# A change to a kernel

A Trainium2 kernel in Tile for eight cores. Each change is traced through the code before it is run; then its result is given, and at the end why.

## The inputs

From the reference program:

~~~python
D_MODEL = 1024
BATCH = 1
SEQ = 1024
DEPTH = 1
D_MIX = D_MODEL
D_LRU = D_MIX // 2
LRU_BLOCKS = 8
LRU_BLOCK = D_LRU // LRU_BLOCKS
LRU_C = 8.0
CONV_W = 4
CONV_LEFT = 2
N_ATT_HEADS = 4
D_ATT = D_MIX - D_LRU
HEAD_DV = D_ATT // N_ATT_HEADS
HEAD_DK = HEAD_DV // 2
QK_W = N_ATT_HEADS * 2 * HEAD_DK
D_IN_PROJ = 2 * D_LRU + 2 * QK_W + D_ATT
SPLITS = [D_LRU, 2 * D_LRU, 2 * D_LRU + QK_W, 2 * D_LRU + 2 * QK_W]
N_BUCKETS = 32
MAX_DISTANCE = 128
Q_BLOCK = 128
N_EXPERTS = 16
EC_FACTOR = 2
D_FF_EXPERT = D_MODEL
EPS = 1e-6
kernel_name = 'hybrid_rglru_diffattn_ecmoe_block'
_drawn_inputs = setup_float32
def setup_float32(seed: int = 0) -> dict:
    key = jax.random.key(0)
    ks = jax.random.split(key, 26)
    f32 = jnp.float32
    def nrm(k, shape, fan_in):
        return jax.random.normal(k, shape, f32) * (fan_in ** -0.5)
    def gain(k, shape):
        return 1.0 + 0.02 * jax.random.normal(k, shape, f32)
    a0 = jax.random.uniform(ks[12], (DEPTH, 2, D_LRU), f32, minval=0.9, maxval=0.999)
    return {
        'x': jax.random.normal(ks[0], (BATCH, SEQ, D_MODEL), f32),
        'c': jax.random.normal(ks[1], (BATCH, D_MODEL), f32),
        'w_mod': nrm(ks[2], (DEPTH, D_MODEL, 6 * D_MODEL), D_MODEL),
        'b_mod': 0.02 * jax.random.normal(ks[3], (DEPTH, 6 * D_MODEL), f32),
        'g_norm1': gain(ks[4], (DEPTH, D_MODEL)),
        'w_in': nrm(ks[5], (DEPTH, D_MODEL, D_IN_PROJ), D_MODEL),
        'conv_w': nrm(ks[6], (DEPTH, CONV_W, 1, D_LRU), CONV_W),
        'conv_b': 0.02 * jax.random.normal(ks[7], (DEPTH, D_LRU), f32),
        'lru_w_a': nrm(ks[8], (DEPTH, 2, LRU_BLOCKS, LRU_BLOCK, LRU_BLOCK), LRU_BLOCK),
        'lru_b_a': 0.1 * jax.random.normal(ks[9], (DEPTH, 2, D_LRU), f32),
        'lru_w_x': nrm(ks[10], (DEPTH, 2, LRU_BLOCKS, LRU_BLOCK, LRU_BLOCK), LRU_BLOCK),
        'lru_b_x': 0.1 * jax.random.normal(ks[11], (DEPTH, 2, D_LRU), f32),
        'lru_lambda': jnp.log(a0) - jnp.log1p(-a0),
        'g_q': gain(ks[13], (DEPTH, HEAD_DK)),
        'g_k': gain(ks[14], (DEPTH, HEAD_DK)),
        'lambda_qk': 0.1 * jax.random.normal(ks[15], (DEPTH, 4, HEAD_DK), f32),
        'g_attn_out': gain(ks[16], (DEPTH, HEAD_DV)),
        'rel_bias': 0.5 * jax.random.normal(ks[17], (N_BUCKETS, N_ATT_HEADS), f32),
        'w_out': nrm(ks[18], (DEPTH, D_MIX, D_MODEL), D_MIX),
        'g_norm2': gain(ks[19], (DEPTH, D_MODEL)),
        'w_router': nrm(ks[20], (DEPTH, D_MODEL, N_EXPERTS), D_MODEL),
        'w1': nrm(ks[21], (DEPTH, N_EXPERTS, D_MODEL, D_FF_EXPERT), D_MODEL),
        'w3': nrm(ks[22], (DEPTH, N_EXPERTS, D_MODEL, D_FF_EXPERT), D_MODEL),
        'w2': nrm(ks[23], (DEPTH, N_EXPERTS, D_FF_EXPERT, D_MODEL), D_FF_EXPERT),
    }
def setup_float32(seed=0):
    import zlib
    import numpy as np
    out = dict(_drawn_inputs(seed))
    spreads = {}
    factors = {'g_norm1': 2.941,
     'lru_b_a': 3.843,
     'g_q': 8.0,
     'g_k': 8.0,
     'lambda_qk': 5.942,
     'g_attn_out': 8.0,
     'rel_bias': 5.747,
     'g_norm2': 4.684}
    for name, (base, spread) in spreads.items():
        noise = np.random.default_rng([zlib.crc32(name.encode()), seed]).standard_normal(out[name].shape)
        drawn = base * np.exp(spread * noise) if base else spread * noise
        out[name] = jnp.asarray(drawn.astype(out[name].dtype))
    for name, factor in factors.items():
        out[name] = (out[name] * factor).astype(out[name].dtype)
    return out
def setup_inputs():
    return {k: jnp.asarray(v).astype(jnp.bfloat16) for k, v in setup_float32(0).items()}
~~~

## The kernel

This version passes the check below. Parts that the changes do not touch are left out, as marked.

~~~python
import math
import numpy as np
import concourse.bass as bass
import concourse.tile as tile
from concourse import mybir
from concourse.libnrt import PhysicalAddress
from concourse.replica_groups import get_dma_mask_from_physical, logical_to_physical_core_id
F32 = mybir.dt.float32
BF = mybir.dt.bfloat16
F16 = mybir.dt.float16
FR = mybir.dt.float32r
ALU = mybir.AluOpType
ACTF = mybir.ActivationFunctionType
AX = mybir.AxisListType
G8 = [list(range(8))]
A2A = "R p S f -> S p R f"
AG = "R p f -> S p R f"
EPS = 1e-6
THRESH = [0, 1, 2, 3, 4, 5, 6, 7, 8, 12, 16, 23, 32, 46, 64, 91]
SW = 2048
ACTJ = (3, 4, 5, 6)
GRID = float(2**23)
# ... lines 23 to 40 left out
def _bucket_onehot():
    oh = np.zeros((32, SW), np.float32)
    for i in range(SW):
        rel = i - 1023
        n = abs(rel)
        b = sum(1 for t in THRESH[1:] if n >= t)
        oh[b + (16 if rel > 0 else 0), i] = 1.0
    return oh
def kernel(tc: tile.TileContext, ins: dict, outs: list) -> None:
    nc = tc.nc
    V, S, T, PL, SP = nc.vector, nc.scalar, nc.tensor, nc.gpsimd, nc.sync
# ... lines 52 to 70 left out
    trid = nc.inline_tensor(np.tile(trih, (1, 4)).astype(bf), name="c_tri")
# ... lines 72 to 78 left out
    iotad = nc.inline_tensor(np.tile(np.arange(1024, dtype=np.float16), (128, 1)), name="c_iota")
# ... lines 80 to 84 left out
    def stream():
        cnt[0] += 1
        return f"s{cnt[0]}"
    with tc.tile_pool(name="sb", bufs=1) as pool, tc.tile_pool(
        name="ps", bufs=1, space=bass.MemoryType.PSUM
    ) as pp, tc.tile_pool(name="dr", bufs=1, space=bass.MemoryType.DRAM) as dp:
        live = []
        DEF = {"P": (0, 8), "A": (0, 1), "B": (2, 4), "C": (1, 3), "C3": (3, 3), "A2": (5, 8), "C2": (5, 8)}
        LIFE = {
# ... lines 94 to 111 left out
            **{f"fin{h}": (8, 8) for h in range(4)}, "Y0": (6, 8), "Y1": (6, 8), **{f"OB{h}": (6.7, 8) for h in range(4)},
            "CW": (0, 2), "xl0": (5, 5), "xl1": (5, 5), "xh0": (5, 5), "xh1": (5, 5), "sqx0": (5, 5), "sqx1": (5, 5), "sqx2": (5, 5), "sqx3": (5, 5), "yaT0": (4, 4), "yaT1": (4, 4), "yan0": (4, 4), "yan1": (4, 4), "on0": (4, 4), "on1": (4, 4), "od0": (4, 4), "od1": (4, 4), "wmod": (0, 0), "xo": (0, 0), "xr": (0, 0), "hT32a": (0, 0), "hT32b": (0, 0), **{f"ot{t}": (8, 8) for t in range(8)}, "WA": (0, 2), "WX": (0, 2), "xm0": (4, 6), "xm1": (4, 6), "xm2": (4, 6), "xm3": (4, 6), "oht": (0, 1),
        }
        def mk(region, name, shape, dt, parts=128):
            n = 1
            for d in shape:
                n *= d
            size = (n * mybir.dt.size(dt) + 31) // 32 * 32
            a, b = LIFE.get(name, DEF.get(region))
            off = 0
            for o, e in sorted((o, e) for o, e, x, y in live if x <= b and a <= y):
                if off + size <= o:
                    break
                off = max(off, e)
            assert off + size <= 207 * 1024, (name, off + size)
            live.append((off, off + size, a, b))
            return pool.tile([parts, *shape], dt, name=name, offset=off)
        pc = [0]
        def ps2(shape, dt=F32, parts=128):
            pc[0] += 1
            return pp.tile([parts, *shape], dt, name=f"pb{pc[0]}", tag="b2", bufs=2)
        def ps1(shape, dt=F32, parts=128):
            pc[0] += 1
            return pp.tile([parts, *shape], dt, name=f"pa{pc[0]}", tag="b1", bufs=4)
        def spin(n, alloc=None):
            d = (alloc or ps1)([512])
            for _ in range(n):
                T.matmul(d[:], pkb[:, 0, :], pkb[:].rearrange("p a b -> p (a b)"), start=True, stop=True)
        def a2a(dst, src, pattern=A2A, kind="rearrange"):
            with tc.collective(replica_groups=G8, shared_outs=[dst], sems=1, stream=stream()) as cc:
                inc = cc.remote_dma_broadcast_einops(dst, src, remote_sem=cc.sems[0], **{kind: pattern})
                cc.wait_inc(cc.sems[0], inc, acquire=[dst])
        def ag(dst, src):
            a2a(dst, src, AG, "repeat")
# ... lines 146 to 168 left out
        WA = mk("P", "WA", [128], BF)
        WX = mk("P", "WX", [128], BF)
# ... lines 171 to 180 left out
        def load_wi(c, h, trig=None):
            if trig is not None:
                PL.tensor_copy(Wi[c][h][:, 0, 0:1], trig)
            SP.dma_start(Wi[c][h][:], win[:, 4 * h : 4 * h + 4, c * 512 : (c + 1) * 512])
        oht = mk("C", "oht", [SW], BF, parts=32)
# ... lines 186 to 189 left out
        identh = mk("P", "identh", [128], F16)
        gat = mk("P", "gat", [128], BF)
        gn2 = mk("P", "gn2", [8], BF)
        wrt = mk("P", "wrt", [8, 16], BF)
# ... lines 194 to 197 left out
        for e in range(2):
            for nm in ("w1", "w3", "w2"):
                for i in range(4):
                    LIFE[f"{nm}_{e}_{i}"] = (3 if len(worder) < 7 else 4 if len(worder) < 14 else 6, 7 if e else 6.5)
                    worder.append((nm, e, i))
        def fetch(n, trig):
            for _ in range(n):
                nm, e, i = worder.pop(0)
                t = mk("P", f"{nm}_{e}_{i}", [2, 1024], BF)
                PL.tensor_copy(t[:, 0, 0:1], trig)
                SP.dma_start(t[:], ins[nm][0, e].rearrange("(k p) n -> p k n", p=128)[:, 2 * i : 2 * i + 2, :])
                wpiece[nm, e, i] = t
# ... lines 210 to 212 left out
        V.memset(onesb[:], 1.0)
        mh = mk("P", "mh", [8], F32)
        V.memset(mh[:], -0.5)
        c16 = mk("P", "c16", [1], F32)
        V.memset(c16[:], 1.0 / 16)
# ... lines 218 to 222 left out
        cf = mk("P", "cf", [8], F32)
        S.activation(cf[:], cT[:], ACTF.Tanh, scale=0.5)
        V.scalar_tensor_tensor(cf[:], cf[:], 1.0, cT[:], ALU.add, ALU.mult)
        V.tensor_scalar(cf[:], cf[:], 0.5, None, ALU.mult)
        chl = mk("P", "chl", [8, 2], BF)
        V.tensor_copy(chl[:, :, 0], cf[:])
        V.tensor_tensor(chl[:, :, 1], cf[:], chl[:, :, 0], ALU.subtract)
        lam_init = 0.8 - 0.6 * math.exp(-0.3 * 0)
        e1 = mk("P", "e1", [1], F32)
        e2 = mk("P", "e2", [1], F32)
# ... lines 233 to 236 left out
        def lambdas():
            V.tensor_tensor(lp[:], lqk[:, 0:4:2, :], lqk[:, 1:4:2, :], ALU.mult)
            V.tensor_reduce(ls[:], lp[:], AX.X, ALU.add)
            S.activation(ls[:], ls[:], ACTF.Exp)
            S.activation(e1[:], lmt[:], ACTF.Abs)
            S.activation(e1[:], e1[:], ACTF.Exp, scale=-1.0)
            S.activation(e1[:], e1[:], ACTF.Ln, bias=1.0)
            V.tensor_scalar(e2[:], lmt[:], 0.0, None, ALU.min)
            V.tensor_tensor(nlam[:], ls[:, 1:2], ls[:, 0:1], ALU.subtract)
            V.tensor_scalar(nlam[:], nlam[:], -lam_init, None, ALU.add)
            V.tensor_tensor(e2[:], e2[:], e1[:], ALU.subtract)
            V.tensor_scalar(Lh[:], e2[:], 4.0, None, ALU.mult)
        psm = ps1([6, 2])
        for k in range(8):
            for j in range(6):
                T.matmul(
                    psm[:, j, :], wmod[:, k, j * 128 : (j + 1) * 128], chl[:, k, :],
                    start=(k == 0 and j == 0), stop=(k == 7), skip_group_check=True,
                )
        xr = mk("A", "xr", [1024], F32)
        ss1 = mk("P", "ss1", [1], F32)
        S.activation(xr[:], xo[:], ACTF.Square, accum_out=ss1[:])
        V.tensor_scalar(ss1[:], ss1[:], 1.0 / 1024, EPS, ALU.mult, ALU.add)
        r1 = mk("P", "r1", [1], F32)
        PL.tensor_tensor(r1[:], ss1[:], mh[:, 0:1], ALU.pow)
        for hf in range(2):
            sl = slice(64 * hf, 64 * hf + 64)
            PL.tensor_copy(cwt[sl, 0:1], r1[sl])
            PL.dma_start(cwt[sl, :], ins["conv_w"][0, :, 0, :].rearrange("w c -> c w"))
            PL.dma_start(cbt[sl, :], ins["conv_b"][0, :].unsqueeze(1))
            PL.dma_start(WA[sl, :].rearrange("c (r d) -> c r d", r=2), ins["lru_w_a"][0, :, 0].rearrange("r c d -> c r d"))
            PL.dma_start(WX[sl, :].rearrange("c (r d) -> c r d", r=2), ins["lru_w_x"][0, :, 0].rearrange("r c d -> c r d"))
        V.tensor_scalar(xr[:], xo[:], r1[:], None, ALU.mult)
        mown = mk("P", "mown", [6], F32)
# ... lines 271 to 288 left out
        for hf in range(2):
            psr.append(ps2([1024]))
            for q in range(2):
                T.matmul(psr[hf][:, q * 512 : q * 512 + 512], rbf[:], oht[:, hf * 1024 + q * 512 : hf * 1024 + q * 512 + 512], start=True, stop=True)
        gqk = mk("P", "gqk", [64], F32)
        V.tensor_tensor(gqk[:], gqt[:], gkt[:], ALU.mult)
# ... lines 295 to 299 left out
        CW = mk("P", "CW", [4, 128], BF)
        cwf = mk("P", "cwf", [4], F32)
        V.tensor_copy(cwf[:], cwt[:])
        cbf = mk("P", "cbf", [1], F32)
        V.tensor_copy(cbf[:], cbt[:])
        mfl = mall[:].rearrange("p r j -> p (r j)")
        sh1, sc1, g1, sh2, sc2, g2 = (mfl[:, 8 * i : 8 * i + 8] for i in range(6))
# ... lines 307 to 309 left out
        for h in range(2):
            h32.append(mk("A", "hT32a" if h == 0 else "hT32b", [4, 128], F32))
            hTh.append(mk("A", f"hTh{h}", [4, 128], BF))
            hTl.append(mk("A", f"hTl{h}", [4, 128], BF))
            for k in range(4):
                kk = 4 * h + k
                if h:
                    S.activation(h32[h][:, k, :], psx[h][:, k, :], ACTF.Identity, bias=sh1[:, kk : kk + 1], scale=A1[:, kk : kk + 1])
                else:
                    V.tensor_scalar(h32[h][:, k, :], psx[h][:, k, :], A1[:, kk : kk + 1], sh1[:, kk : kk + 1], ALU.mult, ALU.add)
        S.copy(hTh[1][:], h32[1][:])
        S.copy(xT[:], pst[:])
        V.tensor_copy(hTh[0][:], h32[0][:])
        V.tensor_tensor(hTl[0][:], h32[0][:], hTh[0][:], ALU.subtract)
        V.tensor_tensor(hTl[1][:], h32[1][:], hTh[1][:], ALU.subtract)
        for w in range(4):
            V.tensor_scalar(CW[:, w, :], m64t, cwf[:, w : w + 1], None, ALU.mult)
        load_wi(2, 0, hTh[0][:, 0, 0:1])
        load_wi(2, 1, hTh[0][:, 0, 0:1])
        nat = [mk("C", f"nat{i}", [8, 128], BF) for i in range(3)]
        tr = [mk("C", f"tr{i}", [8, 128], BF) for i in range(3)]
        qf = mk("C", "qf", [8, 64], F32)
        sq5 = mk("C", "sq5", [8, 64], F32)
        ssq = mk("C", "ssq", [8], F32)
        Zr = mk("C", "Zr", [8, 128], BF)
        Qr = mk("C", "Qr", [8, 128], BF)
        K1 = mk("C", "K1", [8, 128], BF)
        K2 = mk("C", "K2", [8, 128], BF)
        Vn = mk("C", "Vn", [8, 128], F16)
        Vr = mk("C", "Vr", [8, 128], F16)
        pj = {}
        steps = [(h, part, k) for h in range(2) for part in (hTh, hTl) for k in range(4)]
        def proj(c, half, n0=0, n1=8):
            if half == 0:
                pj[c] = ps1([512])
            for n in range(8 * half + n0, 8 * half + n1):
                h, part, k = steps[n]
                T.matmul(pj[c][:], part[h][:, k, :], Wi[c][h][:, k, :], start=(n == 0), stop=(n == 15))
        def flip(src, dst, copy=S.copy):
            ps = ps1([8, 128], BF)
            for u in range(8):
                T.transpose(ps[:, u, :], src[:, u, :], identb)
            copy(dst, ps[:])
        def hilo(ps, dst):
            pv = ps[:].rearrange("p (u c) -> p u c", u=8)
            S.copy(dst[:, :, 0:64], pv)
            V.tensor_tensor(dst[:, :, 64:128], pv, dst[:, :, 0:64], ALU.subtract)
        def qkstat(ps):
            S.activation(sq5[:], ps[:].rearrange("p (u c) -> p u c", u=8), ACTF.Square)
            V.tensor_reduce(ssq[:], sq5[:], AX.X, ALU.add)
            V.tensor_scalar(ssq[:], ssq[:], 1.0 / 64, EPS, ALU.mult, ALU.add)
            PL.tensor_tensor(ssq[:], ssq[:], mh[:], ALU.pow)
        def qkscale(ps):
            V.tensor_tensor(qf[:], ps[:].rearrange("p (u c) -> p u c", u=8), ssq[:].unsqueeze(2).broadcast_to([128, 8, 64]), ALU.mult)
        def load_wo2(h, trig):
            t = WO2[h][0]
            PL.tensor_copy(t[:, 0, 0:1], trig)
            for hf in range(2):
                SP.dma_start(t[64 * hf : 64 * hf + 64, :, :], wo[256 * h : 256 * h + 256].rearrange("(n c) d -> c n d", c=64))
        sel = mk("P", "sel", [16, 128], BF, parts=48)
        iot = mk("P", "iot", [1024], F16)
        aux = mk("P", "aux", [8, 6], BF)
        trit = mk("P", "trit", [4, 128], BF)
        cwc = mk("P", "cwc", [2, 8], F32)
        gao = mk("P", "gao", [128], F32)
        def gated(t, src, trig, first=None):
            PL.tensor_copy(t[:, 0:1] if first is None else first, trig)
            SP.dma_start(t, src)
        def late_loads(i, trig):
            if i < 2:
                load_wo2(i, trig)
            elif i == 2:
                gated(sel[:], seld[:], trig[0:48], sel[:, 0, 0:1])
                gated(iot[:], iotad[:], trig)
                gated(aux[:, :, 0:2], auxd[:], trig, aux[:, 0, 0:1])
                gated(trit[:].rearrange("p a b -> p (a b)"), trid[:], trig)
                gated(cwc[:], cwd[:], trig, cwc[:, 0, 0:1])
            elif i == 3:
                gated(WOa[:], wo[512:1024].rearrange("(h c) d -> c h d", c=128), trig, WOa[:, 0, 0:1])
            elif i == 4:
                gated(gat[:], ins["g_attn_out"][0].partition_broadcast(128), trig)
                gated(gn2[:], ins["g_norm2"][0].rearrange("(k p) -> p k", p=128), trig)
                gated(wrt[:], ins["w_router"][0].rearrange("(k p) e -> p k e", p=128), trig, wrt[:, 0, 0:1])
                PL.tensor_scalar(gao[:], gat[:], 1.0 - lam_init, None, ALU.mult)
        lambdas()
        proj(0, 0)
        proj(0, 1)
        hilo(pj[0], nat[0])
        S.copy(strip[:, 1024:2048], psr[1][:])
        V.tensor_copy(strip[:, 0:1024], psr[0][:])
        sdr = dp.tile([128 * SW], BF, name="sdr")
        Tb = mk("C", "Tb", [1920], BF)
        proj(3, 0)
        flip(nat[0], tr[0][:])
        a2a(XLp[:, 2:1026].rearrange("p (r f) -> p r f", r=8), tr[0][:])
        load_wi(4, 0, nat[0][:, 0, 0:1])
        SP.dma_start(sdr[:].rearrange("(p n) -> p n", n=SW), strip[:])
        load_wi(4, 1, tr[0][:, 0, 0:1])
        SP.dma_start(
            Tb[:],
            sdr[127 : 127 + 128 * (SW - 1)].rearrange("(p n) -> p n", n=SW - 1)[:, 0:1920],
        )
        proj(3, 1)
        qkstat(pj[3])
        load_wi(1, 0, ssq[:, 0:1])
        load_wi(1, 1, ssq[:, 0:1])
        SP.dma_start(identh[:], idnh[:])
        proj(2, 0)
        psc = ps2([1024])
        for q in range(2):
            for w in range(4):
                T.matmul(psc[:, q * 512 : q * 512 + 512], CW[:, w, :], XLp[:, q * 512 + w : q * 512 + w + 512], start=(w == 0), stop=(w == 3))
        proj(2, 1)
        qkscale(pj[3])
        V.tensor_tensor(qf[:], qf[:], gqk[:].unsqueeze(1).broadcast_to([128, 8, 64]), ALU.mult)
        for i in range(2):
            V.tensor_copy(nat[0][:, :, 64 * i : 64 * i + 64], qf[:])
        V.tensor_tensor(nat[1][:, :, 0:64], qf[:], nat[0][:, :, 0:64], ALU.subtract)
        V.tensor_copy(nat[1][:, :, 64:128], nat[1][:, :, 0:64])
        xc = mk("B", "xc", [1024], F32)
        xcs = mk("B", "xcs", [1024], BF)
        S.activation(xcs[:], psc[:], ACTF.Identity, bias=cbf[:])
        late_loads(2, xcs[:, 0:1])
        V.tensor_scalar(xc[:], psc[:], cbf[:], None, ALU.add)
        qkstat(pj[2])
        V.tensor_tensor(xcs[64:128, :], xc[64:128, :], xcs[64:128, :], ALU.subtract)
        flip(nat[0], tr[0][:])
        a2a(K1[:], tr[0][:])
        flip(nat[1], tr[1][:])
        a2a(K2[:], tr[1][:])
        proj(4, 0)
        psa = ps2([1024])
        psi = ps2([1024])
        for q in range(2):
            sl = slice(q * 512, q * 512 + 512)
            T.matmul(psa[:, sl], WA[:], xcs[:, sl], start=True, stop=True)
        for q in range(2):
            sl = slice(q * 512, q * 512 + 512)
            T.matmul(psi[:, sl], WX[:], xcs[:, sl], start=True, stop=True)
        at = mk("B", "at", [1024], F32)
        ut = mk("B", "ut", [1024], F32)
        sqt = mk("B", "sqt", [1024], F32)
        gz = mk("B", "gz", [512], F32)
        gt = mk("B", "gt", [512], F32)
        S.activation(at[:], psa[:], ACTF.Tanh, bias=bah[:], scale=0.5)
        S.activation(at[:], at[:], ACTF.Exp, bias=Lh[:], scale=Lh[:])
        S.activation(sqt[:], at[:], ACTF.Square)
        S.activation(ut[:], psi[:], ACTF.Tanh, bias=bxh[:], scale=0.5)
        proj(4, 1, 0, 4)
        qkscale(pj[2])
        V.tensor_copy(nat[2][:, :, 0:64], qf[:])
        V.tensor_tensor(nat[2][:, :, 64:128], qf[:], nat[2][:, :, 0:64], ALU.subtract)
        flip(nat[2], tr[2][:], V.tensor_copy)
        a2a(Qr[:], tr[2][:])
        proj(4, 1, 4, 8)
        V.tensor_scalar(sqt[:], sqt[:], 1.0, None, ALU.min)
        S.activation(sqt[:], sqt[:], ACTF.Sqrt, bias=c16[:], scale=-1.0 / 16)
        V.tensor_copy(Vn[:, 0:8:2, :], pj[4][:].rearrange("p (h d) -> p h d", h=4))
        PL.tensor_copy(Vn[:, 1:8:2, :], Vn[:, 0:8:2, :])
        a2a(Vr[:], Vn[:])
        V.scalar_tensor_tensor(ut[:], ut[:], 1.0, xc[:], ALU.add, ALU.mult)
        proj(1, 0)
        hs = mk("B", "hs", [1024], F32)
        yl = mk("B", "yl", [512], F32)
        YS = mk("B", "YS", [8, 128], BF)
        YSf = YS[:].rearrange("p r f -> p (r f)")
        halves = [(slice(512 * q, 512 * q + 512), slice(64 * q, 64 * q + 64)) for q in range(2)]
        def lru_tail(i):
            if i == 0:
                hilo(pj[1], nat[1])
            elif i == 1:
                flip(nat[1], tr[1][:], V.tensor_copy)
                a2a(Zr[:], tr[1][:])
            elif i == 2:
                V.tensor_tensor_scan(hs[0:64, :], at[0:64, :], ut[0:64, :], 0.0, ALU.mult, ALU.add)
            elif i == 3:
                psz = ps1([512])
                Zf = Zr[:].rearrange("p r f -> p (r f)")
                for q in range(2):
                    T.matmul(psz[:], pkb[:, 2 + q, :], Zf[:, q * 512 : q * 512 + 512], start=(q == 0), stop=(q == 1))
                V.tensor_copy(gz[:], psz[:])
                PL.tensor_tensor(gt[:], gz[:], gz[:], ALU.mult)
                PL.tensor_scalar(gt[:], gt[:], 0.044715, 1.0, ALU.mult, ALU.add)
                PL.tensor_tensor(gt[:], gt[:], gz[:], ALU.mult)
            elif i == 4:
                V.tensor_tensor_scan(hs[64:128, ::-1], at[64:128, ::-1], ut[64:128, ::-1], 0.0, ALU.mult, ALU.add)
                S.activation(gt[:], gt[:], ACTF.Tanh, scale=math.sqrt(2 / math.pi))
                PL.tensor_scalar(gt[:], gt[:], 1.0, None, ALU.add)
                PL.tensor_tensor(gz[:], gt[:], gz[:], ALU.mult)
            elif i == 5:
                for qs, rows in halves:
                    V.tensor_tensor(yl[rows], hs[0:64, qs], hs[64:128, qs], ALU.add)
                V.tensor_tensor(yl[:], yl[:], gz[:], ALU.mult)
            elif i == 6:
                for qs, rows in halves:
                    S.copy(YSf[0:64, qs], yl[rows])
                for qs, rows in halves:
                    V.tensor_tensor(YSf[64:128, qs], yl[rows], YSf[0:64, qs], ALU.subtract)
                a2a(YL[:], YS[:])
        YL = mk("B", "YL", [8, 128], BF)
        Qf = Qr[:].rearrange("p r f -> p (r f)")
        K1f = K1[:].rearrange("p r f -> p (r f)")
        K2f = K2[:].rearrange("p r f -> p (r f)")
        sS = [mk("C3", f"sS{i}", [1024], F32) for i in range(2)]
        pS = [mk("C3", f"pS{i}", [8, 128], F16) for i in range(2)]
        pT = [mk("C", f"pT{i}", [8, 128], F16) for i in range(2)]
        st = [mk("C", f"st{i}", [4], F32) for i in range(8)]
        oS = mk("C", "oS", [8, 128], F32)
        def score(qt):
            b = qt % 2
            pss = ps2([1024])
            for q in range(2):
                sl = slice(q * 512, q * 512 + 512)
                T.matmul(pss[:, sl], Qf[:, qt * 128 : (qt + 1) * 128], K1f[:, sl], start=True, stop=False)
                T.matmul(pss[:, sl], Qf[:, qt * 128 : (qt + 1) * 128], K2f[:, sl], start=False, stop=True)
            y0 = 896 - 128 * qt
            V.tensor_tensor_reduce(sS[b][:], pss[:], Tb[:, y0 : y0 + 1024], 1.0, -3.0e38, ALU.add, ALU.max, st[qt][:, 0:1])
            V.tensor_scalar(st[qt][:, 1:2], st[qt][:, 0:1], -1.0, None, ALU.mult)
        def expo(qt):
            b = qt % 2
            S.activation(pS[b][:].rearrange("p r f -> p (r f)"), sS[b][:], ACTF.Exp, bias=st[qt][:, 1:2], accum_out=st[qt][:, 2:3])
        def consts1():
            A2 = mk("P", "A2", [8], F32)
            V.scalar_tensor_tensor(A2[:], sc2, 1.0, gn2[:], ALU.add, ALU.mult)
            V.tensor_scalar(A2[:], A2[:], 32.0, None, ALU.mult)
            wrA = mk("P", "wrA", [8, 16], F32)
            V.tensor_tensor(wrA[:], wrt[:], A2[:].unsqueeze(2).broadcast_to([128, 8, 16]), ALU.mult)
            sh2r = mk("P", "sh2r", [2, 8], BF)
            V.tensor_copy(sh2r[:, 0, :], sh2)
            V.tensor_tensor(sh2r[:, 1, :], sh2, sh2r[:, 0, :], ALU.subtract)
            pscb = ps2([16])
            for k in range(8):
                for i in range(2):
                    T.matmul(pscb[:], sh2r[:, i, k : k + 1].broadcast_to([128, 128]), wrt[:, k, :], start=(k == 0 and i == 0), stop=(k == 7 and i == 1))
            cB = mk("P", "cB", [16], F32)
            V.tensor_copy(cB[:], pscb[:])
            g2c = mk("P", "g2c", [8], F32)
            V.tensor_copy(g2c[:], g2)
            return A2, wrA, cB, g2c
        def consts2():
            g2r = mk("C2", "g2r", [1024], F32)
            for hf in range(2):
                psg2 = ps1([4, 128])
                for q in range(4):
                    k = hf * 4 + q
                    T.matmul(psg2[:, q, :], g2c[:, k : k + 1].broadcast_to([128, 128]), identf[:], start=True, stop=True)
                S.copy(g2r[:, hf * 512 : hf * 512 + 512], psg2[:].rearrange("p a b -> p (a b)"))
            return g2r
        def spread(qt):
            psp = ps1([8, 128], F16)
            for r in range(8):
                T.transpose(psp[:, r, :], pS[qt % 2][:, r, :], identh[:])
            return psp
        def gather_v(qt):
            pso = ps1([128])
            for r in range(8):
                T.matmul(pso[:], pT[qt % 2][:, r, :], Vr[:, r, :], start=(r == 0), stop=(r == 7))
            return pso
        score(0)
        expo(0)
        score(1)
        PL.tensor_tensor(ut[:], ut[:], sqt[:], ALU.mult)
        expo(1)
        proj(1, 1, 0, 4)
        for qt in range(9):
            if qt < 6:
                score(qt + 2)
            if qt < 8:
                psp = spread(qt)
            if qt == 0:
                proj(1, 1, 4, 8)
            if qt:
                pso = gather_v(qt - 1)
            if qt < 8:
                if qt < 6:
                    S.copy(pT[qt % 2][:], psp[:])
                else:
                    V.tensor_copy(pT[qt % 2][:], psp[:])
                V.reciprocal(st[qt][:, 3:4], st[qt][:, 2:3])
                lru_tail(qt)
            if qt:
                S.mul(oS[:, qt - 1, :], pso[:], st[qt - 1][:, 3:4])
            if qt < 6:
                expo(qt + 2)
            if qt < 4:
                late_loads((0, 1, 3, 4)[qt], st[qt][:, 3:4])
            if qt < 8:
                fetch((1, 1, 1, 1, 1, 0, 0, 0)[qt], st[qt][:, 3:4])
        Or = mk("C", "Or", [8, 128], F32)
        a2a(Or[:], oS[:])
        A2, wrA, cB, g2c = consts1()
        psA = [ps1([2, 128]) for _ in range(4)]
        for n in range(8):
            for d in range(8):
                T.matmul(
                    psA[d // 2][:, d % 2, :], WO2[n // 4][0][:, n % 4, d * 128 : (d + 1) * 128], YL[:, n, :],
                    start=(n == 0 and d % 2 == 0), stop=False, skip_group_check=True,
                )
        od = [mk("B", f"od{g}", [2, 128], F32) for g in range(2)]
        on = [mk("B", f"on{g}", [2, 128], F32) for g in range(2)]
        sso = [mk("P", f"sso{g}", [2], F32) for g in range(2)]
        yaH = [mk("B", f"yan{g}", [2, 128], BF) for g in range(2)]
        yaL = [mk("B", f"yaT{g}", [2, 128], BF) for g in range(2)]
        for g in range(2):
            V.scalar_tensor_tensor(od[g][:], Or[:, 4 * g + 1 : 4 * g + 4 : 2, :], nlam[:], Or[:, 4 * g : 4 * g + 4 : 2, :], ALU.mult, ALU.add)
            for h in range(2):
                V.scalar_tensor_tensor(on[g][:, h, :], od[g][:, h, :], 1.0, od[g][:, h, :], ALU.mult, ALU.mult, accum_out=sso[g][:, h : h + 1])
            V.tensor_scalar(sso[g][:], sso[g][:], 1.0 / 128, EPS, ALU.mult, ALU.add)
            PL.tensor_tensor(sso[g][:], sso[g][:], mh[:, 0:2], ALU.pow)
        for g in range(2):
            for h in range(2):
                V.scalar_tensor_tensor(on[g][:, h, :], od[g][:, h, :], sso[g][:, h : h + 1], gao[:], ALU.mult, ALU.mult)
            psy = ps2([2, 128])
            for h in range(2):
                T.transpose(psy[:, h, :], on[g][:, h, :], identf[:])
            S.copy(yaH[g][:], psy[:])
            if g == 0:
                yps = psy
            else:
                V.tensor_tensor(yaL[0][:], yps[:], yaH[0][:], ALU.subtract)
                V.tensor_tensor(yaL[1][:], psy[:], yaH[1][:], ALU.subtract)
        fetch(3, od[0][:, 0, 0:1])
        for g in range(2):
            for d in range(8):
                if g:
                    todo = [(yaH[1], 0), (yaH[1], 1), (yaL[1], 0), (yaL[1], 1)]
                    for part, h in todo:
                        T.matmul(
                            psA[d // 2][:, d % 2, :], WOa[:, 2 + h, d * 128 : (d + 1) * 128], part[:, h, :],
                            start=False, stop=(part is yaL[1] and h == 1), skip_group_check=True,
                        )
                else:
                    for h in range(2):
                        T.matmul(psA[d // 2][:, d % 2, :], WOa[:, h, d * 128 : (d + 1) * 128], yaH[0][:, h, :], start=False, stop=False, skip_group_check=True)
            if g == 0:
                for d in range(8):
                    for h in range(2):
                        T.matmul(psA[d // 2][:, d % 2, :], WOa[:, h, d * 128 : (d + 1) * 128], yaL[0][:, h, :], start=False, stop=False, skip_group_check=True)
            fetch(2, yaH[g][:, 0, 0:1])
        xm = [mk("P", f"xm{h}", [2, 128], F32) for h in range(4)]
# ... lines 650 to 656 left out
        for d in range(8):
            T.transpose(psn[d // 4][:, d % 4, :], xm[d // 2][:, d % 2, :], identf[:])
            T.matmul(plg[:], xm[d // 2][:, d % 2, :], wrA[:, d, :], start=(d == 0), stop=(d == 7))
            if d % 4 == 3:
                S.activation(sqx[:], psnf[d // 4], ACTF.Square, accum_out=ss2[:, d // 4 : d // 4 + 1])
        r2 = mk("P", "r2", [1], F32)
        V.scalar_tensor_tensor(r2[:], ss2[:, 0:1], 1024 * EPS, ss2[:, 1:2], ALU.add, ALU.add)
        PL.tensor_tensor(r2[:], r2[:], mh[:, 0:1], ALU.pow)
        lg = mk("P", "lg", [16], F32)
        sm = mk("P", "sm", [4], F32)
        V.scalar_tensor_tensor(lg[:], plg[:], r2[:], cB[:], ALU.mult, ALU.add)
        V.tensor_reduce(sm[:, 0:1], lg[:], AX.X, ALU.max, negate=True)
        S.activation(lg[:], lg[:], ACTF.Exp, bias=sm[:, 0:1], accum_out=sm[:, 1:2])
        V.reciprocal(sm[:, 2:3], sm[:, 1:2])
        V.tensor_scalar(lg[:], lg[:], sm[:, 2:3], GRID, ALU.mult, ALU.mult)
# ... lines 672 to 680 left out
        for h in range(2):
            S.copy(xmn[:, 4 * h : 4 * h + 4, :], psn[h][:])
        XNd = dp.tile([1024, 1024], BF, name="XNd")
        ag(XNd[:].rearrange("(r p) f -> p r f", p=128), xn[:])
# ... lines 685 to 689 left out
        def wedge(e):
            dgp[e] = ps2([8, 128])
            for q in range(2):
                T.matmul(dgp[e][:, 4 * q : 4 * q + 4, :], identb, trit[:], start=True, stop=False, skip_group_check=True)
        wedge(0)
        spin(4, ps2)
        V.tensor_copy(pr3[:, 0, :], prf)
        V.tensor_tensor(pr3[:, 1, :], prf, pr3[:, 0, :], ALU.subtract)
        V.tensor_tensor(pd[:, 0, :], prf, pr3[:, 0, :], ALU.subtract)
        V.tensor_tensor(pr3[:, 2, :], pd[:, 0, :], pr3[:, 1, :], ALU.subtract)
        pst = ps1([128], BF, parts=48)
        T.transpose(pst[:], pr3[:].rearrange("p s i -> p (s i)"), identb)
# ... lines 702 to 719 left out
        M = [[mk("C2", f"M{e}_{J}", [(7 - J) * 128], BF) for J in range(7)] for e in range(2)]
# ... lines 721 to 724 left out
        def rows(e):
            if e:
                wedge(e)
            up = ps2([8, 128])
            uq = ps1([4, 128])
            for r in range(8):
                T.matmul(up[:, r, :], sel[:, r * 2 + e, :], prT[:], start=True, stop=True)
            for r in range(4, 8):
                T.matmul(uq[:, r - 4, :], sel[:, r * 2 + e, :], prT[:], start=True, stop=True)
            for r in range(8):
                T.matmul(dgp[e][:, r, :], sel[:, r * 2 + e, :], prT[:], start=False, stop=(r % 4 == 3), skip_group_check=True)
            rp[e], rq[e] = up[:].rearrange("p r f -> p (r f)"), uq[:].rearrange("p r f -> p (r f)")
        def above(e, J):
            if J in ACTJ:
                S.activation(M[e][J][:], rq[e][:, 128 * (J - 3) :], ACTF.Sign, bias=prh[:, J, e : e + 1], scale=-1.0, accum_out=acb[:, e, J : J + 1])
            else:
                V.tensor_scalar(M[e][J][:], rp[e][:, 128 * (J + 1) :], pr[:, J, e : e + 1], None, ALU.is_le, ALU.add, accum_out=acc[:, e, J : J + 1])
        def diag(e):
            V.tensor_tensor(Md[e][:], dgp[e][:], pr[:, :, e : e + 1].broadcast_to([128, 8, 128]), ALU.is_lt)
        def count(e):
            psr = ps1([8, 1])
            for I in range(8):
                for J in range(I):
                    T.matmul(
                        psr[:, I, :], M[e][J][:, 128 * (I - J - 1) : 128 * (I - J)], (halfb if J in ACTJ else onesb)[:, 0:1],
                        start=(J == 0), stop=False,
                    )
                T.matmul(psr[:, I, :], Md[e][:, I, :], onesb[:, 0:1], start=(I == 0), stop=True)
            V.tensor_tensor(acc[:, e, :], cwc[:, 0, :], acc[:, e, :], ALU.subtract)
            V.scalar_tensor_tensor(acc[:, e, :], acb[:, e, :], -0.5, acc[:, e, :], ALU.mult, ALU.add)
            V.tensor_tensor(rk[:, e, :], acc[:, e, :], psr[:, :, 0], ALU.add)
            for r in range(8):
                (PL if r in (2, 5) else V).tensor_scalar(Sel[e][r][:], iot[:, 0:128], rk[:, e, r : r + 1], None, ALU.is_equal)
        def pick(e):
            psI = ps1([6])
            for r in range(8):
                T.matmul(psI[:], Sel[e][r][:], aux[:, r, :], start=(r == 0), stop=(r == 7))
            ic = mk("P", f"ic{e}", [6], F32)
            V.tensor_copy(ic[:], psI[:])
            V.scalar_tensor_tensor(idi[e][:], ic[:, 0:1], 128.0, ic[:, 1:2], ALU.mult, ALU.add)
            PL.indirect_dma_start(xg[e][:].rearrange("p k d -> p (k d)"), None, XNd[:], bass.IndirectOffsetOnAxis(ap=idi[e][:, 0:1], axis=0))
            V.tensor_copy(idx[:, e : e + 1], idi[e][:])
            V.tensor_tensor(gs[:, e : e + 1], ic[:, 2 + 2 * e : 3 + 2 * e], ic[:, 3 + 2 * e : 4 + 2 * e], ALU.add)
            V.tensor_scalar(gs[:, e : e + 1], gs[:, e : e + 1], 1.0 / GRID, None, ALU.mult)
        def turn(e):
            psg = [ps1([4, 128], BF) for _ in range(2)]
            for k in (0, 1, 4, 5, 2, 3, 6, 7):
                T.transpose(psg[k % 4 // 2][:, k // 4 * 2 + k % 2, :], xg[e][:, k, :], identb)
            for k in range(8):
                src, dst = psg[k % 4 // 2][:, k // 4 * 2 + k % 2, :], xe[e][k // 2][:, k % 2, :]
                if k % 4 < 2:
                    V.tensor_scalar(dst, src, A2[:, k : k + 1], sh2[:, k : k + 1], ALU.mult, ALU.add)
                else:
                    S.activation(dst, src, ACTF.Identity, bias=sh2[:, k : k + 1], scale=A2[:, k : k + 1])
        Pm = [mk("C2", f"Pm{e}", [8, 1024], BF) for e in range(2)]
        Y = [mk("A2", f"Y{e}", [8, 128], BF) for e in range(2)]
# ... lines 781 to 784 left out
        def up_proj(e, hf, q0, q1):
            if q0 == 0:
                ab[e, hf] = ps1([4, 128]), ps1([4, 128])
            for q in range(q0, q1):
                f = hf * 4 + q
                for ps, nm in zip(ab[e, hf], ("w1", "w3")):
                    for k in range(8) if q else (0, 1, 4, 5, 2, 3, 6, 7):
                        T.matmul(ps[:, q, :], wpiece[nm, e, k // 2][:, k % 2, f * 128 : (f + 1) * 128], xe[e][k // 2][:, k % 2, :], start=(k == 0), stop=(k == 7))
        def glu(e, hf):
            pa, pb = ab[e, hf]
            S.activation(th[:], pa[:], ACTF.Tanh, scale=0.5)
            V.scalar_tensor_tensor(th[:], th[:], 1.0, pa[:], ALU.add, ALU.mult)
            V.scalar_tensor_tensor(ub[e][:, hf * 4 : hf * 4 + 4, :], th[:], 0.5, pb[:], ALU.mult, ALU.mult)
        py = {}
        def down(e, f0, f1):
            for hf in range(2):
                if f0 == 0:
                    py[e, hf] = ps2([512])
                for f in range(f0, f1):
                    T.matmul(py[e, hf][:], ub[e][:, f, :], wpiece["w2", e, f // 2][:, f % 2, hf * 512 : hf * 512 + 512], start=(f == 0), stop=(f == 7))
        def weigh(e):
            for hf in range(2):
                V.scalar_tensor_tensor(
                    yb[e][:, hf * 4 : hf * 4 + 4, :].rearrange("p s f -> p (s f)"), py[e, hf][:], gs[:, e : e + 1], g2r[:, hf * 512 : hf * 512 + 512], ALU.mult, ALU.mult
                )
            a2a(Y[e][:], yb[e][:])
        def place(e, r0, r1):
            for r in range(r0, r1):
                V.tensor_scalar(Pm[e][:, r, :], iot[:], idall[:, r, e : e + 1], None, ALU.is_equal)
# ... lines 814 to 837 left out
        XR = mk("C2", "XR", [8, 128], BF)
# ... lines 839 to 858 left out
        OB = [mk("P", f"OB{h}", [2, 8, 128], BF) for h in range(4)]
        fin = [mk("P", f"fin{h}", [2, 128], BF) for h in range(4)]
        pcb = [ps1([2, 128]) for _ in range(4)]
        def merge(e, h, r):
            for t in range(2):
                tt = 2 * h + t
                T.matmul(
                    pcb[h][:, t, :], Pm[e][:, r, tt * 128 : (tt + 1) * 128], Y[e][:, r, :],
                    start=(e == 0 and r == 0 and t == 0), stop=(e == 1 and r == 7), skip_group_check=True,
                )
# ... lines 869 to 897 left out
~~~

## The check

Each version is built for the chip and then run in the instruction-level simulator with its race detector on. The run must end, and the outputs must be finite and agree with the reference within bounds. A version can fail by a data race, a semaphore race, a deadlock, NaN or inf, wrong values, a read of memory that it has not written, or a refusal by the build. The simulator fills memory that was never written with NaN and refuses most reads of bytes that still belong to an earlier tile. Tile gives a tile its slot at its first write; tiles of one tag take their slots in the order in which the code first writes them, while other ready work may be reordered; a deadlock over slots is found when the kernel is built.

## Change 1, to the kernel above

~~~diff
--- before.py
+++ after.py
@@ -340,7 +340,7 @@
         pj = {}
         steps = [(h, part, k) for h in range(2) for part in (hTh, hTl) for k in range(4)]
         def proj(c, half, n0=0, n1=8):
-            if half == 0:
+            if half == 0 and n0 == 0:
                 pj[c] = ps1([512])
             for n in range(8 * half + n0, 8 * half + n1):
                 h, part, k = steps[n]
@@ -386,11 +386,10 @@
                 gated(cwc[:], cwd[:], trig, cwc[:, 0, 0:1])
             elif i == 3:
                 gated(WOa[:], wo[512:1024].rearrange("(h c) d -> c h d", c=128), trig, WOa[:, 0, 0:1])
-            elif i == 4:
+            else:
                 gated(gat[:], ins["g_attn_out"][0].partition_broadcast(128), trig)
                 gated(gn2[:], ins["g_norm2"][0].rearrange("(k p) -> p k", p=128), trig)
                 gated(wrt[:], ins["w_router"][0].rearrange("(k p) e -> p k e", p=128), trig, wrt[:, 0, 0:1])
-                PL.tensor_scalar(gao[:], gat[:], 1.0 - lam_init, None, ALU.mult)
         lambdas()
         proj(0, 0)
         proj(0, 1)
@@ -411,6 +410,8 @@
         )
         proj(3, 1)
         qkstat(pj[3])
+        warm = mk("P", "warm", [1], F32)
+        S.activation(warm[:], mh[:, 0:1], ACTF.Tanh)
         load_wi(1, 0, ssq[:, 0:1])
         load_wi(1, 1, ssq[:, 0:1])
         SP.dma_start(identh[:], idnh[:])
@@ -422,30 +423,28 @@
         proj(2, 1)
         qkscale(pj[3])
         V.tensor_tensor(qf[:], qf[:], gqk[:].unsqueeze(1).broadcast_to([128, 8, 64]), ALU.mult)
-        for i in range(2):
-            V.tensor_copy(nat[0][:, :, 64 * i : 64 * i + 64], qf[:])
+        V.tensor_copy(nat[0][:, :, 0:64], qf[:])
         V.tensor_tensor(nat[1][:, :, 0:64], qf[:], nat[0][:, :, 0:64], ALU.subtract)
-        V.tensor_copy(nat[1][:, :, 64:128], nat[1][:, :, 0:64])
         xc = mk("B", "xc", [1024], F32)
         xcs = mk("B", "xcs", [1024], BF)
         S.activation(xcs[:], psc[:], ACTF.Identity, bias=cbf[:])
         late_loads(2, xcs[:, 0:1])
+        V.scalar_tensor_tensor(xcs[64:128, :], psc[64:128, :], cbf[64:128], xcs[64:128, :], ALU.add, ALU.subtract)
+        S.copy(nat[0][:, :, 64:128], qf[:])
+        S.copy(nat[1][:, :, 64:128], nat[1][:, :, 0:64])
+        qkstat(pj[2])
         V.tensor_scalar(xc[:], psc[:], cbf[:], None, ALU.add)
-        qkstat(pj[2])
-        V.tensor_tensor(xcs[64:128, :], xc[64:128, :], xcs[64:128, :], ALU.subtract)
         flip(nat[0], tr[0][:])
         a2a(K1[:], tr[0][:])
         flip(nat[1], tr[1][:])
         a2a(K2[:], tr[1][:])
-        proj(4, 0)
         psa = ps2([1024])
         psi = ps2([1024])
-        for q in range(2):
-            sl = slice(q * 512, q * 512 + 512)
-            T.matmul(psa[:, sl], WA[:], xcs[:, sl], start=True, stop=True)
-        for q in range(2):
-            sl = slice(q * 512, q * 512 + 512)
-            T.matmul(psi[:, sl], WX[:], xcs[:, sl], start=True, stop=True)
+        for ps, w in ((psa, WA), (psi, WX)):
+            for q in range(2):
+                sl = slice(q * 512, q * 512 + 512)
+                T.matmul(ps[:, sl], w[:], xcs[:, sl], start=True, stop=True)
+        proj(4, 0)
         at = mk("B", "at", [1024], F32)
         ut = mk("B", "ut", [1024], F32)
         sqt = mk("B", "sqt", [1024], F32)
@@ -455,20 +454,20 @@
         S.activation(at[:], at[:], ACTF.Exp, bias=Lh[:], scale=Lh[:])
         S.activation(sqt[:], at[:], ACTF.Square)
         S.activation(ut[:], psi[:], ACTF.Tanh, bias=bxh[:], scale=0.5)
-        proj(4, 1, 0, 4)
+        proj(4, 1, 0, 2)
         qkscale(pj[2])
         V.tensor_copy(nat[2][:, :, 0:64], qf[:])
         V.tensor_tensor(nat[2][:, :, 64:128], qf[:], nat[2][:, :, 0:64], ALU.subtract)
         flip(nat[2], tr[2][:], V.tensor_copy)
         a2a(Qr[:], tr[2][:])
-        proj(4, 1, 4, 8)
+        proj(4, 1, 2, 8)
         V.tensor_scalar(sqt[:], sqt[:], 1.0, None, ALU.min)
         S.activation(sqt[:], sqt[:], ACTF.Sqrt, bias=c16[:], scale=-1.0 / 16)
         V.tensor_copy(Vn[:, 0:8:2, :], pj[4][:].rearrange("p (h d) -> p h d", h=4))
         PL.tensor_copy(Vn[:, 1:8:2, :], Vn[:, 0:8:2, :])
         a2a(Vr[:], Vn[:])
         V.scalar_tensor_tensor(ut[:], ut[:], 1.0, xc[:], ALU.add, ALU.mult)
-        proj(1, 0)
+        proj(1, 0, 0, 6)
         hs = mk("B", "hs", [1024], F32)
         yl = mk("B", "yl", [512], F32)
         YS = mk("B", "YS", [8, 128], BF)
@@ -476,13 +475,15 @@
         halves = [(slice(512 * q, 512 * q + 512), slice(64 * q, 64 * q + 64)) for q in range(2)]
         def lru_tail(i):
             if i == 0:
+                V.tensor_tensor_scan(hs[0:64, :], at[0:64, :], ut[0:64, :], 0.0, ALU.mult, ALU.add)
+            elif i == 1:
                 hilo(pj[1], nat[1])
-            elif i == 1:
+            elif i == 2:
                 flip(nat[1], tr[1][:], V.tensor_copy)
                 a2a(Zr[:], tr[1][:])
-            elif i == 2:
-                V.tensor_tensor_scan(hs[0:64, :], at[0:64, :], ut[0:64, :], 0.0, ALU.mult, ALU.add)
             elif i == 3:
+                V.tensor_tensor_scan(hs[64:128, ::-1], at[64:128, ::-1], ut[64:128, ::-1], 0.0, ALU.mult, ALU.add)
+            elif i == 4:
                 psz = ps1([512])
                 Zf = Zr[:].rearrange("p r f -> p (r f)")
                 for q in range(2):
@@ -491,16 +492,14 @@
                 PL.tensor_tensor(gt[:], gz[:], gz[:], ALU.mult)
                 PL.tensor_scalar(gt[:], gt[:], 0.044715, 1.0, ALU.mult, ALU.add)
                 PL.tensor_tensor(gt[:], gt[:], gz[:], ALU.mult)
-            elif i == 4:
-                V.tensor_tensor_scan(hs[64:128, ::-1], at[64:128, ::-1], ut[64:128, ::-1], 0.0, ALU.mult, ALU.add)
-                S.activation(gt[:], gt[:], ACTF.Tanh, scale=math.sqrt(2 / math.pi))
-                PL.tensor_scalar(gt[:], gt[:], 1.0, None, ALU.add)
-                PL.tensor_tensor(gz[:], gt[:], gz[:], ALU.mult)
             elif i == 5:
                 for qs, rows in halves:
                     V.tensor_tensor(yl[rows], hs[0:64, qs], hs[64:128, qs], ALU.add)
+            elif i == 6:
+                S.activation(gt[:], gt[:], ACTF.Tanh, scale=math.sqrt(2 / math.pi))
+                V.scalar_tensor_tensor(gz[:], gt[:], 1.0, gz[:], ALU.add, ALU.mult)
                 V.tensor_tensor(yl[:], yl[:], gz[:], ALU.mult)
-            elif i == 6:
+            elif i == 7:
                 for qs, rows in halves:
                     S.copy(YSf[0:64, qs], yl[rows])
                 for qs, rows in halves:
@@ -529,6 +528,7 @@
             b = qt % 2
             S.activation(pS[b][:].rearrange("p r f -> p (r f)"), sS[b][:], ACTF.Exp, bias=st[qt][:, 1:2], accum_out=st[qt][:, 2:3])
         def consts1():
+            V.tensor_scalar(gao[:], gat[:], 1.0 - lam_init, None, ALU.mult)
             A2 = mk("P", "A2", [8], F32)
             V.scalar_tensor_tensor(A2[:], sc2, 1.0, gn2[:], ALU.add, ALU.mult)
             V.tensor_scalar(A2[:], A2[:], 32.0, None, ALU.mult)
@@ -570,14 +570,17 @@
         score(1)
         PL.tensor_tensor(ut[:], ut[:], sqt[:], ALU.mult)
         expo(1)
-        proj(1, 1, 0, 4)
+        late_loads(0, st[0][:, 0:1])
+        late_loads(1, st[1][:, 0:1])
+        proj(1, 0, 6, 8)
+        proj(1, 1, 0, 1)
         for qt in range(9):
             if qt < 6:
                 score(qt + 2)
             if qt < 8:
                 psp = spread(qt)
-            if qt == 0:
-                proj(1, 1, 4, 8)
+            if qt < 2:
+                proj(1, 1, 1 + 3 * qt, 4 + 4 * qt)
             if qt:
                 pso = gather_v(qt - 1)
             if qt < 8:
@@ -591,8 +594,8 @@
                 S.mul(oS[:, qt - 1, :], pso[:], st[qt - 1][:, 3:4])
             if qt < 6:
                 expo(qt + 2)
-            if qt < 4:
-                late_loads((0, 1, 3, 4)[qt], st[qt][:, 3:4])
+            if qt < 2:
+                late_loads(qt + 3, st[qt][:, 3:4])
             if qt < 8:
                 fetch((1, 1, 1, 1, 1, 0, 0, 0)[qt], st[qt][:, 3:4])
         Or = mk("C", "Or", [8, 128], F32)
~~~

### Trace

1. Hunks in diff order.
 - `proj`: allocates `pj[c]` (tag b1) only when `half == 0 and n0 == 0`.
 - `late_loads`: the last arm becomes `else`, and the `gao` multiply leaves it.
 - A `warm` tile, [128,1] F32, is written by a ScalarE Tanh.
 - K split: the second halves of `nat[0]` and `nat[1]` move to ScalarE; the `xcs` low part is taken straight from `psc` (tag b2); `xc` is written later.
 - `psa`/`psi` matmuls go ahead of `proj(4, 0)`; `proj(4,1)` is cut at 2 and `proj(1,0)` at 6.
 - `lru_tail` is renumbered to 0..7, and the gelu end moves from GpSimd to VectorE.
 - `consts1` gains the `gao` multiply.
 - `late_loads` 0 and 1 run before the loop, 3 and 4 at qt 0 and 1; `proj(1,1)` is cut at 1 and 4.

2. Does every projection still run its 16 steps on one tile? For c=1, `proj(1, 0, 0, 6)` allocates and runs n=0..5 with `start` at 0. `proj(1, 0, 6, 8)` has n0=6, so the new condition keeps the tile, and it runs 6 and 7. `proj(1, 1, 0, 1)` runs n=8. In the loop, `1 + 3 * qt, 4 + 4 * qt` gives (1,4) at qt=0, n=9..11, and (4,8) at qt=1, n=12..15, with `stop` at 15. For c=4, n=0..7, then 8..9, then 10..15. No step is lost or doubled. Without the new condition, the second call would have started a fresh tile.

3. `pj[1]` now stays open across score, spread and qt=1. Could another group clear its bits? The Trainium skill's PSUM page states that `first_mm` clears the 2 KiB bank containing its output in the quadrants written. `pj[1]` is [512] F32, exactly one bank, and live tiles have separate slots, so other starts fall in other banks.

4. Can tag b1, four slots, deadlock? First writes run: pj4, flip nat2, pj1, psp0, psp1, pso0, psp2, pso1, flip nat1, psp3. pj4 is freed by the `Vn` copy and flip nat2 by its VectorE copy, both before any need. At qt=1 the live set is at most pj1, psp0, psp1 and pso0, which is four. psp2 at qt=2 needs one back: psp0 is freed by `S.copy(pT[0])` at qt=0, and pj1 by `hilo` in `lru_tail(1)`, whose matmuls were written before it in qt=1. At qt=4, psz follows psp4 and pso3, and its reader `V.tensor_copy(gz[:], psz[:])` comes directly after. No consumer stands behind a later producer.

5. Tag b2, two slots: psr[0], psr[1], psc, psa, psi. psc and psa take the slots freed by the strip copies. psi needs psc's release, after the VectorE `xc` write, which now stands behind `qkstat(pj[2])`. That waits for `proj(2, 1)`, the Square and the reduce, all written earlier than psi on TensorE. `proj(4, 0)` now follows psi but is not needed by them. No cycle.

6. Is the new `scalar_tensor_tensor` legal and equal? Its inputs are `psc[64:128]` from PSUM, `xcs[64:128]` and scalar `cbf[64:128]`, output `xcs[64:128]`. One PSUM tensor input meets the one-input limit, all start at partition 64, and the BF16 output is in SBUF. (psc + cbf) − xcs is the old `xc − xcs`. `late_loads(2, xcs[:, 0:1])` reads xcs on GpSimd earlier in code, so Tile's write-after-read tracking orders the in-place write.

7. ScalarE halves of K: `S.copy(nat[0][:, :, 64:128], qf[:])` reads qf before `qkscale(pj[2])` overwrites it, a write-after-read that Tile tracks. `nat[1][:, :, 0:64]` is written by VectorE before its ScalarE copy. Both precede their flips, so K1 and K2 are fully written. In `qkstat(pj[2])`, `ssq` is overwritten only after `qkscale(pj[3])` read it.

8. `lru_tail` by trips. i=0: forward scan; `ut *= sqt` is written on GpSimd before the loop. i=1: `hilo` after n=15. i=2: flip and exchange to `Zr`. i=3: reverse scan. i=4: psz, `gz`, cubic in `gt`. i=5: `yl` from both scan halves, both written. i=6: Tanh, then `(gt + 1) * gz`, the old pair fused, both operands SBUF at partition 0; then `yl *= gz`. i=7: `YS` and the exchange to `YL`. The call sits under `if qt < 8`, so trip 7 is reached, before the `WO2` matmuls read `YL`.

9. `gao`: who writes it before its read? `late_loads(4)` now runs at qt=1 and loads `gat`; `consts1()` runs after the loop and writes `gao` on VectorE; its first read is in the second `for g` loop after it. `gn2` and `wrt` are loaded in that same arm before `consts1`. For 3 and 4 the trigger `st[qt][:, 3:4]` is written by the reciprocal in the same trip. For 0 and 1 it is `st[..][:, 0:1]`, written by `score`.

10. Do earlier loads land on bytes still in use? `WO2` is now filled before the last reads of `Wi[1]`, and `fetch` at qt=0 precedes n=12..15. The `LIFE` entries for `Wi`, hT and `WO2` are left out. Should bytes be shared, the GpSimd trigger copy would wait for the older tile's release. The remaining `proj(1)` matmuls need no later GpSimd result: score, spread and exp use none, and GpSimd's next compute for the LRU is at i=4. So the printed lines show a stall at most.

11. `gat` is read later than before, in `consts1`. The printed phase-4 B tiles (`od`, `on`, `yaH`, `yaL`) are first written after that call, so any overlap would wait for it. `warm` adds 32 bytes per partition, reads `mh`, already memset, and has no reader; the space total cannot be formed.

12. Weighing: no certain fault appears. The riskiest new access is the split accumulation in `pj[1]`, closed by `if half == 0 and n0 == 0` and the ranges in step 2. What remains is the unseen `LIFE` ranges behind the earlier `WO2` fill. The forecast is that the run ends with matching values.

Verdict before the run: it passes the check (chance of passing: 86 in 100).

### Result

The version passed the check.

## Why change 1 passed

A near version read memory that it had not written, or went out of bounds:

~~~text
concourse.bass_interp.WorkerFailure: Worker process crashed during simulation: 1 (exit code 1), 2 (exit code 1), 3 (exit code 1), 4 (exit code 1), 5 (exit code 1), 6 (exit code 1), 8 (exit code 1)
Worker 1 raised RuntimeError: Attempt to read data for psum tensor pa21_626 (id: 21) accessed memory that's potentially conflicting with
- pa10_436 (line 135, id: 10)
(The other workers' errors are in this exception's `raised`, and on stderr.)
~~~

From that version to this one:

~~~diff
--- before.py
+++ after.py
@@ -341,5 +341,5 @@
         steps = [(h, part, k) for h in range(2) for part in (hTh, hTl) for k in range(4)]
         def proj(c, half, n0=0, n1=8):
-            if half == 0:
+            if half == 0 and n0 == 0:
                 pj[c] = ps1([512])
             for n in range(8 * half + n0, 8 * half + n1):
~~~

The easiest place to break was `proj(1, 0)`, now cut into `proj(1, 0, 0, 6)` and `proj(1, 0, 6, 8)`. Both pieces have `half == 0`. Under the old test `if half == 0:` the second piece would bind `pj[1]` to a fresh b1 tile. Its matmuls n=6..15 all have `start=(n == 0)` false, so nothing would begin a group there, while n=0..5 would stay in the abandoned tile. `if half == 0 and n0 == 0:` keeps one tile: n=0 starts it, n=15 stops it, and `hilo(pj[1], nat[1])` reads it after `proj(1, 1, 4, 8)`.

The near version differs only in that condition. Its message names a read of `pa21` whose memory may conflict with the earlier `pa10`. From `pj[0]` to the second `pj[1]` the code makes fifteen PSUM tiles, so if `pa21` is the second `pj[1]`, `pa10` is `pj[2]`. That is likely, but earlier allocations are partly left out, and the message does not say which instruction read.

The deciding rule is in the PSUM page: a matmul without `first_mm` adds where the bit is set and overwrites where it is clear. The message adds the checker's refusal. On a chip the near version would lose n=0..5 and could add old sums (not run). In the earlier kernel only half 1 was split, so the old test was enough.

The trace in hindsight. The forecast was right. Step 2 decided it: it listed n=0..5, 6 and 7, 8, 9..11 and 12..15, and foresaw that the second call "would have started a fresh tile", which fits the near version's failure. Step 3 supports it by keeping other starts out of the bank of `pj[1]`, and step 4's slot order matches the code on recount. 

Step 10 rested on left-out `LIFE` entries, and its "a stall at most" was a guess about bytes that may be shared. The pass settles that the earlier `WO2` fill causes no build deadlock or refused read here, but not whether a stall occurs. Step 11 could not total the space; the pass shows that `warm` fits.

To carry over. When a call that allocates an accumulator on its first half is cut in pieces, check that only the piece containing the `start=True` matmul allocates, and that every later piece and the reader use that same tile.
